# A change to a kernel

A Trainium2 kernel in raw Bass. Each change is traced through the code before it is run; then its result is given, and at the end why.

## The inputs

From the reference program:

~~~python
D_MODEL = 1024
BATCH = 1
SEQ = 512
DEPTH = 1
DEC_BATCH = 8
DEC_SEQ = 8
PAST_LEN = 4096
PAGE_SIZE = 128
N_META = 16
SSD_INNER = 2 * D_MODEL
SSD_HEAD_DIM = 64
SSD_HEADS = SSD_INNER // SSD_HEAD_DIM
SSD_GROUPS = 4
SSD_HPG = SSD_HEADS // SSD_GROUPS
SSD_STATE = 128
SSD_CONV = 4
SSD_CONV_DIM = SSD_INNER + 2 * SSD_GROUPS * SSD_STATE
SSD_CHUNK = 128
SC_WIDTH = D_MODEL
SC_CONV = 3
N_EGROUPS = 4
EXPERTS_PER_GROUP = 8
N_EXPERTS = N_EGROUPS * EXPERTS_PER_GROUP
TOP_K = 2
D_EXPERT = D_MODEL // 4
EPS = 1e-6
COL_SIZES = (SSD_INNER, SSD_CONV_DIM, SSD_HEADS, SC_WIDTH, SC_WIDTH, SC_WIDTH, D_MODEL, D_MODEL)
IN_COLS = sum(COL_SIZES)
kernel_name = 'hybrid_ssd_shortconv_hiermoe_step'
~~~

The reference program's inputs, by name, type and shape:

~~~text
x_prompt: float32 [1, 512, 1024]
x_sample: float32 [8, 8, 1024]
state_ssm: float32 [1, 8, 32, 64, 128]
state_ssd_conv: float32 [1, 8, 3, 3072]
state_short_conv: float32 [1, 8, 2, 1024]
meta_tokens: float32 [16, 1024]
ln1_w: float32 [1, 1024]
w_in: float32 [1, 1024, 10272]
ssd_conv_w: float32 [1, 4, 3072]
ssd_conv_b: float32 [1, 3072]
ssd_dt_bias: float32 [1, 32]
ssd_A_log: float32 [1, 32]
ssd_D: float32 [1, 32]
ssd_norm_w: float32 [1, 2048]
w_ssd_out: float32 [1, 2048, 1024]
sc_conv_w: float32 [1, 3, 1024]
w_sc_out: float32 [1, 1024, 1024]
w_o: float32 [1, 1024, 1024]
ln2_w: float32 [1, 1024]
w_rg: float32 [1, 1024, 4]
b_rg: float32 [1, 4]
w_re: float32 [1, 1024, 32]
b_re: float32 [1, 32]
w_gate: float32 [1, 4, 8, 1024, 256]
w_up: float32 [1, 4, 8, 1024, 256]
w_down: float32 [1, 4, 8, 256, 1024]
final_norm_w: float32 [1024]
~~~

## The kernel

This version passes the check below. Parts that the changes do not touch are left out, as marked.

~~~python
import concourse.bass as bass
from concourse import mybir
from contextlib import ExitStack
F32 = mybir.dt.float32
F32R = mybir.dt.float32r
I32 = mybir.dt.int32
ALU = mybir.AluOpType
ACT = mybir.ActivationFunctionType
AX = mybir.AxisListType
P = 128
D = 1024
DEPTH_K = D // P
N_META, SEQ = 16, 512
TP = N_META + SEQ
NSEQ, SLEN = 8, 8
TS = NSEQ * SLEN
T = TP + TS
TILES = 5
ROWS = [P] * 4 + [T - 4 * P]
LASTP = TP - 4 * P
HALF = TP // 2
HEADS, HD, NST, GROUPS = 32, 64, 128, 4
HPG = HEADS // GROUPS
INNER = HEADS * HD
GW = INNER // GROUPS
GK = GW // P
CONV = INNER + 2 * GROUPS * NST
XT_TILES = CONV // P
COL_Z, COL_X = 0, INNER
COL_DT = COL_X + CONV
COL_SB = COL_DT + HEADS
COL_SC, COL_SH = COL_SB + D, COL_SB + 2 * D
COL_GSSD, COL_GSC = COL_SB + 3 * D, COL_SB + 4 * D
XH, SH = 3, 2
XROW, SROW = XH + SLEN, SH + SLEN
XPAD, SPAD = XH + TP + NSEQ * XROW, SH + TP + NSEQ * SROW
XCONV, SCONV = XPAD - XH, SPAD - SH
NEG, NE, EPG, FE = 4, 32, 8, 256
FK = FE // P
CAP = 96
ROUNDS = -(-(T - CAP) // CAP)
SLOTS = CAP * (1 + ROUNDS)
EPS = 1e-6
TAIL = XH * (1 + NSEQ)
STAIL = SH * (1 + NSEQ)
BLK = 8 * P
PAIRS, MAIN = NE // 2, 64
OVER = CAP - MAIN
DUMP, NO_TOKEN = T, 2048
UNROLL = 4
def tok(i):
    return slice(i * P, i * P + ROWS[i])
def build(nc, ins, outs):
    ctx = ExitStack()
    with ctx:
        def sem(name):
            return ctx.enter_context(nc.semaphore(name))
        def sb(name, shape, dt=F32):
            return ctx.enter_context(nc.sbuf_tensor(name, shape, dt))[tuple(slice(None) for _ in shape)]
        def bank(name, shape):
            return ctx.enter_context(nc.psum_tensor(name, shape, F32))[tuple(slice(None) for _ in shape)]
        ident = sb("ident", [P, P])
        m_le = sb("m_le", [P, P])
        m_gt = sb("m_gt", [P, P])
        ones = sb("ones", [P, P])
        R4 = ROWS[4]
        m_le4 = sb("m_le4", [R4, R4])
        m_gt4 = sb("m_gt4", [R4, R4])
        m_blk4 = sb("m_blk4", [R4, R4])
        eps = sb("eps", [P, 1])
        stat = sb("stat", [P, 4, TILES])
        svec = sb("svec", [P, 8, 20])
        dnv = sb("dnv", [P, 16, 2])
        xvec = sb("xvec", [P, XT_TILES, 29])
        xtail = sb("xtail", [P, XT_TILES, TAIL])
        stail = sb("stail", [P, 8, STAIL])
        dt_, da = sb("dt", [P, TILES, HEADS]), sb("da", [P, TILES, HEADS])
        e_acum, dte, dec = (sb(n, [P, TILES, HEADS]) for n in ("e_acum", "dte", "dec"))
        sdec = sb("sdec", [R4, HEADS])
        dg = sb("dg", [P, GK, 2])
        BIG, RING, AREA = 40 * T, 6 * BLK, 19852
        with (nc.sbuf_tensor("big", [P, BIG], F32) as big, nc.sbuf_tensor("ring", [P, RING], F32) as ring,
              nc.sbuf_tensor("area", [P, AREA], F32) as area):
            big, ring, area = big[:, :], ring[:, :], area[:, :]
        h_parts, _, u_parts = sb("h_parts", [P, 16 * T], F32R), sb("merged_place", [P, 8 * T]), sb("u_parts", [P, 16 * T], F32R)
        ring_parts, area_parts = sb("ring_parts", [P, RING], F32R), sb("area_parts", [P, AREA], F32R)
        def rows_at(where, at, k):
            return where[:, at:at + k * T].rearrange("p (k t) -> p k t", k=k)
        hT_hi, hT_lo = rows_at(h_parts, 0, 8), rows_at(h_parts, 8 * T, 8)
        mT = rows_at(big, 16 * T, 8)
        hT = mT
        sco_hi, sco_lo = rows_at(u_parts, 0, 8), rows_at(u_parts, 8 * T, 8)
        uT, uT_hi = rows_at(big, 24 * T, 16), rows_at(area_parts, 2048, 16)
        uT_lo = rows_at(u_parts, 0, 16)
        def carve(at, shape, area=area, size=AREA):
            n = 1
            for s in shape:
                n *= s
            v = area[:, at:at + n]
            assert at + n <= size, (at, n)
            if len(shape) == 2:
                v = v.rearrange("p (a b) -> p a b", a=shape[0])
            if len(shape) == 3:
                v = v.rearrange("p (a b c) -> p a b c", a=shape[0], b=shape[1])
            return v, at + n
# ... lines 106 to 123 left out
        WDT = 8 * HEADS
        wdt_hi, wdt_lo = (area_parts[:, so + n * (WDT + P):so + (n + 1) * (WDT + P)] for n in range(2))
        dt_rows, _ = carve(so + 2 * (WDT + P), [T])
        xdt, o = carve(0, [2, GW])
        xte, o = carve(o, [2, GW])
        xT, o = carve(o, [GK, T])
        bT, o = carve(o, [T])
        cT, o = carve(o, [T])
        sz, o = carve(o, [GK, T])
        raw, o = carve(o, [2, XPAD])
        h0T_more, _ = carve(o, [2, GW])
        cv, o = carve(o, [2, XPAD])
        rbuf, o = carve(o, [2, 4 * P])
        bmask, _ = carve(o - 8 * P, [NSEQ, NST])
        wts, o = carve(o, [2, 4 * P])
        rms, _ = carve(o, [T])
        ytok, o = carve(o, [GW])
        cbm, o = carve(o, [P])
        hs, o = carve(o, [GK, NSEQ, NST])
        h0T, o = carve(o, [2, GW])
        st_at = o
        st, o = carve(o, [GW])
        cmask, o = carve(o, [10 * R4])
        btok, o = carve(o, [2, NST])
        df, o = carve(o, [GK, NSEQ])
        dx = xdt[:, 1, :]
        sq = xT
        sg, _ = carve(0, [3, T])
        sg_more, _ = carve(st_at, [2, T])
        WE = 3 * 2048
        tails, _ = carve(16 * T, [CONV + D], big, BIG)
# ... lines 155 to 163 left out
        before, b = carve(b, [TILES - 1, NE], big, B5)
# ... lines 165 to 188 left out
        tok_of, _ = carve(24 * T, [2 * TILES, NE], big, B5)
# ... lines 190 to 213 left out
        def expert_slot(u):
            v = ring[:, 0:WE] if u == 3 else area[:, u * WE:(u + 1) * WE]
            return (v[:, 0:2048].rearrange("p (k f) -> p k f", k=8), v[:, 2048:4096].rearrange("p (k f) -> p k f", k=8),
                    v[:, 4096:6144].rearrange("p (k f) -> p k f", k=FK))
        wexp = [expert_slot(u) for u in range(UNROLL)]
        h2_rows = nc.dram_tensor("h2_rows", [T, D], F32).ap()
        id_tab = nc.dram_tensor("id_tab", [NE * SLOTS, 1], F32).ap()
        y_sum = nc.dram_tensor("y_sum", [DUMP + 1, D], F32).ap()
        y_half = y_sum.rearrange("r (h c) -> (r h) c", h=2)
        y_later = nc.dram_tensor("y_later", [NE * ROUNDS * CAP, D], F32).ap()
# ... lines 224 to 228 left out
        pool_chain, dve_chain, act_chain = sem("pool_chain"), sem("dve_chain"), sem("act_chain")
# ... lines 230 to 237 left out
        h_hi, h_lo, s_sco, s_sz, u_hi, u_lo = (sem(n) for n in ("h_hi", "h_lo", "s_sco", "s_sz", "u_hi", "u_lo"))
# ... lines 239 to 246 left out
        p_so, so_out, s_uz, s_sq, p_gn, s_rm, s_so = (
            sem(n) for n in ("p_so", "so_out", "s_uz", "s_sq", "p_gn", "s_rm", "s_so"))
        p_tl, s_tl, tails_out = sem("p_tl"), sem("s_tl"), sem("tails_out")
        s_un = sem("s_un")
# ... lines 251 to 266 left out
        def s_block(turn, b):
            return turn * 6 + b, turn * 3 + b // 2, b % 2, turn * 3 + b // 2
        def o1_block(f, b):
            return f * 2 + (24 + b), f + 12, b % 2, f + 12
        def g_block(turn, b):
            return turn * 10 + (40 + b), turn * 5 + (20 + b // 2), b % 2, turn * 5 + (20 + b // 2)
        def gate_block(n):
            at, q = (80 + n, n) if n < 4 else (76 + n + 4 * (n // 2), 2 + n + 2 * (n // 2 - 2))
            return at, at // 2, q % 2, 40 + q // 2
        def mix_block(f, h):
            at, q = (84, 90, 96, 100)[f // 2] + f % 2 * 2 + h, (4, 8, 12, 14)[f // 2] + f % 2
            return at, at // 2, q % 2, 40 + q // 2
        def gate_at(n):
            return sg[:, n % 4, :] if n % 4 < 2 else sg_more[:, n % 4 - 2, :]
        BLOCKS = 104
        held = {}
        def hold(eng, s, value):
            eng.wait_ge(s, value)
            eng.sem_inc(held[id(eng)], 1)
        STATE_ORDER = (2, 6, 0, 3, 7, 1, 4, 5)
        STATE_ROUNDS = ((2, 6), (0, 3, 7), (1, 4), (5,))
        def h0_at(b):
            j = STATE_ORDER.index(b)
            return h0T[:, j % 4, :] if j % 4 < 2 else h0T_more[:, j % 4 - 2, :]
        def strip_of(b):
            return slice(0, 32) if b < 2 else slice(32, 64) if b < 6 else slice(64, R4)
        def hs_tiles(k):
            last = (pT, pO)[k % 2]
            return ((slice(32, 64), slice(2, 6), acc[k % 2][:, 1, :]), (slice(0, 32), slice(0, 2), acc[k % 2][:, 0, 256:512]),
                    (slice(64, R4), slice(6, 8), last[:, 0:256]))
        def conv_tile(turn, c):
            return turn + (20 if c == 0 else 16) if c < 2 else turn * GK + (c - 2)
        def chain(eng, s, start, turn=0, per_turn=0):
            k = [0]
            def link(instr):
                k[0] += 1
                instr.then_inc(s, 1)
                eng.wait_ge(s, turn * per_turn + (start + k[0]))
                if per_turn:
                    assert k[0] <= per_turn, "per_turn"
            link.count = k
            return link
        def halves(v):
            return v[:, 0:TP].rearrange("p (a b) -> p a b", a=2), v[:, TP:T]
        def pad_parts(v, hist, row):
            a = v[:, hist:hist + TP].rearrange("p (a b) -> p a b", a=2)
            b = v[:, hist + TP:hist + TP + NSEQ * row].rearrange("p (s c) -> p s c", c=row)
            return a, b[:, :, hist:row]
        def conv_parts(v, hist, row):
            a = v[:, 0:TP].rearrange("p (a b) -> p a b", a=2)
            b = v[:, hist + TP:hist + TP + NSEQ * row].rearrange("p (s c) -> p s c", c=row)
            return a, b[:, :, 0:SLEN]
        def acc_parts(a):
            return a[:, :, 0:HALF], a[:, 1, HALF:HALF + TS]
        seqs = "p (s c) -> p s c"
        def cols(w, at, n):
            c = slice(at, at + n) if isinstance(at, int) else bass.ds(at, n)
            return w[:, c].rearrange("(k p) f -> p k f", p=P)
        def w_in_cols(at, n):
            return cols(ins["w_in"][0], at, n)
        block = ctx.enter_context(nc.Block())
        @block.sync
        def _(sp):
# ... lines 330 to 338 left out
            def load_block(where, b, src):
                n = where[0]
                hold(sp, lo_done, n + 1)
                sp.dma_start(w_raw[b % 2], src).then_inc(raw_in[b % 2], 16)
# ... lines 343 to 364 left out
            def load_cb(g):
                load_block(g_block(g, 0), 0, w_in_cols(g * P + (COL_X + INNER + GROUPS * NST), P))
                load_block(g_block(g, 1), 1, w_in_cols(g * P + (COL_X + INNER), P))
            def load_gates(first, count):
                for n in range(first, first + count):
                    load_block(gate_block(n), n, w_in_cols(COL_GSSD + n * P, P))
# ... lines 371 to 415 left out
            def load_expert(e, u, done_sem):
                for part, w in zip(wexp[u], (wg, wu, wd)):
                    src = w[bass.ds(e, 1)].rearrange("o p k f -> (o p) k f")
                    sp.dma_start(part, src).then_inc(done_sem, 16)
            def expert_of(n):
                return n // 16 * 16 + n % 2 * EPG + n // 2 % EPG
            def load_gate_up(n):
                for part, w in zip(wexp[n % 4][0:2], (wg, wu)):
                    sp.dma_start(part, w[expert_of(n)]).then_inc(gu_in[n // 2 % 2], 16)
            def load_down(n):
                sp.dma_start(wexp[n % 4][2], wd[expert_of(n)]).then_inc(dn_in[n // 2 % 2], 16)
# ... lines 427 to 450 left out
            with sp.If(n_most > CAP):
                sp.wait_ge(r_tab, 16 * 2 * TILES)
                with sp.Fori(0, NE) as e:
                    with sp.Fori(0, ROUNDS) as r:
                        n = e * ROUNDS + r
                        hold(sp, f_out, n * 16 + 1)
                        load_expert(e, 0, f_w)
                        sp.dma_start(idf[:, :], id_tab[bass.ds(e * SLOTS + r * CAP + CAP, CAP), :]).then_inc(f_id, 16)
            yp, ys = outs[0][0], outs[1].rearrange("b s d -> (b s) d")
            for i in range(TILES):
# ... lines 461 to 469 left out
            sp.wait_ge(tails_out, 16 * 4)
        def pe_block(pe, where, b, hi, lo, first=True, last=True, part=None):
            n_, _, a, ause = where
            s = b % 2
            if part in (None, 0):
                pe.wait_ge(lo_done, n_ + 3)
                if first:
                    pe.wait_ge(acc_free[a], ause + 1)
            m = None
            for k in range(8):
                for w, x in ((w_hi, hi), (w_hi, lo), (w_lo, hi)):
                    for h in (range(2) if part is None else (part,)):
                        n = HALF if h == 0 else T - HALF
                        m = nc.tensor.matmul(acc[a][:, h, 0:n], w[s][:, k, :], x[:, k, h * HALF:h * HALF + n],
                                             start=first and k == 0 and w is w_hi and x is hi,
                                             stop=last and k == 7 and w is w_lo)
            if part in (None, 1):
                m.then_inc(w_done, 1)
        @block.tensor
        def _(pe):
# ... lines 490 to 521 left out
            def vectors(at, bank_):
                for k in range(12):
                    m = nc.tensor.transpose(bank_[:, 29 * k:29 * k + 29], v3[0:29, (at + k) * P:(at + k + 1) * P], ident[0:29, 0:29])
                m.then_inc(s_vtr, 1)
            vectors(0, pY)
            def o1_turn(f):
                pe_block(pe, o1_block(f, 0), 0, hT_hi, hT_lo)
                pe.wait_ge(s_sco, 8)
                pe_block(pe, o1_block(f, 1), 1, sco_hi, sco_lo)
# ... lines 531 to 541 left out
            for i in range(TILES):
# ... lines 543 to 548 left out
                nc.tensor.matmul(pY[:, 320 + i * 32:352 + i * 32], ones[0:last_prompt, :], da[0:last_prompt, i, :],
                                 start=True, stop=True)
            nc.tensor.matmul(pS[0:R4, 0:HEADS], m_blk4[:, :], da[0:R4, 4, :], start=True, stop=True).then_inc(s_cum, 1)
            with pe.Fori(2, 8) as f:
                o1_turn(f)
            pe.wait_ge(s_dta, 7)
            pe_block(pe, g_block(0, 0), 0, hT_hi, hT_lo)
            with pe.Fori(0, GROUPS) as g:
# ... lines 557 to 559 left out
                pe.wait_ge(s_silu, g * 6 + 8)
                pe.wait_ge(s_rm, g + 1)
                for i in range(TILES):
                    r = ROWS[i]
# ... lines 564 to 570 left out
                    for q in range(2):
# ... lines 572 to 577 left out
                        nc.tensor.matmul(pS[0:r, 0:4 * r], gt[0:r, 0:r], rbuf[0:r, q, 0:4 * r],
                                         start=True, stop=True).then_inc(p_seg, 1)
                    pe.wait_ge(s_cb, g * 5 + (i + 1))
                    pe.wait_ge(s_bt, g * 5 + (i + 1))
                    if i < 4:
                        nc.tensor.matmul(pO[0:r, :], cT[:, tok(i)], st, start=True, stop=True).then_inc(p_yo, 1)
                    else:
                        pe.wait_ge(s_xd, g * 5 + 5)
# ... lines 586 to 593 left out
                        def h0_transpose(j):
                            if j >= 4:
                                pe.wait_ge(s_h0, g * 8 + (j - 3))
                            for k in range(GK):
                                m = nc.tensor.transpose(acc[j % 4 // 2][:, j % 2, k * P:(k + 1) * P],
                                                        hs[:, k, STATE_ORDER[j], :], ident[:, :])
                            m.then_inc(p_h0, 1)
                        def state_round(n):
                            for b in STATE_ROUNDS[n]:
                                s = strip_of(b)
                                at = (b + 1) * R4 + s.start
                                m = nc.tensor.matmul(pO[s, :], cmask[:, at:at + s.stop - s.start], h0_at(b),
                                                     start=b in (2, 6), stop=b in (1, 5, 7))
                            m.then_inc(p_yb, 1)
                        for j in range(4):
                            h0_transpose(j)
                        pe.wait_ge(s_cm, g + 1)
                        nc.tensor.matmul(pO[0:32, :], cmask[:, 0:32], st, start=True, stop=False)
                        pe.wait_ge(s_h0, g * 8 + 2)
                        state_round(0)
# ... lines 614 to 626 left out
                    for h in range(HPG):
                        m = nc.tensor.matmul(pY[0:r, h * HD:(h + 1) * HD], wts[0:r, h // 4, (h % 4) * r:(h % 4 + 1) * r],
                                             xdt[0:r, i % 2, h * HD:(h + 1) * HD], start=True, stop=True)
                    m.then_inc(p_y, 1)
                    kk = r if i < 4 else LASTP
                    pe.wait_ge(s_exp, g * 10 + (2 * i + 3))
                    nc.tensor.matmul(pS[:, :], btok[0:kk, i % 2, :], xte[0:kk, i % 2, :], start=True, stop=True
                                     ).then_inc(p_sn, 1)
                    if i == 4:
# ... lines 636 to 638 left out
                        def state_update(k):
                            for rows, seqs_, out in hs_tiles(k):
                                m = nc.tensor.matmul(out, xte[rows, 0, k * P:(k + 1) * P], bmask[rows, seqs_, :],
                                                     start=True, stop=True)
                            m.then_inc(p_hs, 1)
                        state_update(0)
                        state_update(1)
                    pe.wait_ge(s_y2, g * 5 + (i + 2))
                    for k in range(GK):
                        m = nc.tensor.transpose(pY[:, k * P:k * P + r], ytok[0:r, k * P:(k + 1) * P], ident[0:r, 0:r])
                    m.then_inc(p_yt, 1)
                pe.wait_ge(s_st, g * 6 + 6)
                for k in range(GK):
                    m = nc.tensor.transpose(pS[:, k * P:(k + 1) * P], st[:, k * P:(k + 1) * P], ident[:, :])
                m.then_inc(p_so, 1)
                for k in range(2, GK):
                    pe.wait_ge(s_hs, g * 4 + (k - 1))
                    state_update(k)
                pe.wait_ge(s_hs, g * 4 + 3)
                pe_block(pe, g_block(g, 10), 10, hT_hi, hT_lo)
                pe.wait_ge(s_hs, g * 4 + 4)
                pe.wait_ge(s_so, g + 1)
                pe.wait_ge(s_sq, g + 1)
                for h, pb in ((0, pT), (1, pS)):
                    n = HALF if h == 0 else T - HALF
                    for k in range(GK):
                        m = nc.tensor.matmul(pb[:, 0:n], ones[:, :], sq[:, k, h * HALF:h * HALF + n],
                                             start=k == 0, stop=k == GK - 1)
                m.then_inc(p_gn, 1)
            for n in range(1, 4):
                pe_block(pe, gate_block(n), n, hT_hi, hT_lo)
            for f in range(8):
                for h in range(2):
                    pe.wait_ge(h_lo, TILES + 1)
                    pe.wait_ge(u_lo, 1 + 2 * h)
                    pe_block(pe, mix_block(f, h), h, uT_hi[:, 8 * h:8 * h + 8, :], uT_lo[:, 8 * h:8 * h + 8, :],
                             first=h == 0, last=h == 1)
                if f in (1, 3):
                    for n in range(f + 3, f + 5):
                        pe_block(pe, gate_block(n), n, hT_hi, hT_lo)
            pe.wait_ge(o_m, 16)
            for h in range(2):
                pe.wait_ge(wo_in[h], 16)
                for i in range(TILES):
# ... lines 683 to 685 left out
                    for k in range(8):
                        if n == 0 and k == 7:
                            pe.wait_ge(o_m, 17)
                        m = nc.tensor.matmul(acc[n % 4 // 2][0:ROWS[i], n % 2, :], mT[:, k, tok(i)], wo[h][:, k, :],
# ... lines 690 to 693 left out
            def logits(i):
                r = ROWS[i]
                pe.wait_ge(r_h2T, i + 1)
                for k in range(8):
                    m = nc.tensor.matmul(pY[0:r, i * 36:i * 36 + 36], h2T[:, i % 2, k, 0:r], router_w[:, k, :],
                                         start=k == 0, stop=k == 7)
                m.then_inc(r_lg, 1)
# ... lines 701 to 731 left out
            def of_pairs(x, j):
                return x.rearrange("p (a j e) -> p a j e", a=2, j=2)[:, :, j, :]
# ... lines 734 to 743 left out
            nc.tensor.matmul(pY[:, 192:192 + NE], ones[:, :], before[:, TILES - 2, :], start=True, stop=False)
            nc.tensor.matmul(pY[:, 192:192 + NE], ones[0:R4, :], mm[0:R4, TILES - 1, :], start=False, stop=True).then_inc(r_pos, 1)
            def to_rows(u, s):
                for k in range(8):
                    m = nc.tensor.transpose(acc[0][:, k // 4, (k % 4) * CAP:(k % 4 + 1) * CAP],
                                            xe[u][0:CAP, k:D:8], ident[0:CAP, 0:CAP])
                m.then_inc(s, 1)
            def gate_up(u, uu, bank_, s):
                for n, w in ((0, wexp[u][0]), (1, wexp[u][1])):
                    for ft in range(FK):
                        for k in range(8):
                            m = nc.tensor.matmul(bank_[:, (n * FK + ft) * CAP:(n * FK + ft + 1) * CAP],
                                                 w[:, k, ft * P:(ft + 1) * P], xeT[uu][:, k, :], start=k == 0, stop=k == 7)
                m.then_inc(s, 1)
            def down(u, uu, banks_, s):
                for h in range(2):
                    for ft in range(FK):
                        m = nc.tensor.matmul(banks_[h], gs[uu][:, ft, :], wexp[u][2][:, ft, h * 512:(h + 1) * 512],
                                             start=ft == 0, stop=ft == FK - 1)
                m.then_inc(s, 1)
            down_banks = [(acc[1][0:CAP, 0, :], acc[1][0:CAP, 1, :]), (pY[0:CAP, :], pO[0:CAP, :])]
            def gate_up_w(e, k):
                w = ring[:, 0:WE] if e % 4 == 3 else area[:, e % 4 * WE:(e % 4 + 1) * WE]
                return w[:, 0:2 * 2048].rearrange("p (n k f) -> p n k f", n=2, k=8)[:, :, k, :]
            def main_of(j):
                return slice(MAIN * j, MAIN * j + MAIN)
            def over_of(q):
                return slice(OVER * q, OVER * q + OVER)
            def turn_main(p):
                pe.wait_ge(xe_in[p % 2], 32 * (p // 2 + 1))
                if p >= 1:
                    pe.wait_ge(m_xe, 2 * (p - 1) + 1)
                for k in range(8):
                    m = nc.tensor.transpose(acc[0][:, k // 4, (k % 4) * P:(k % 4 + 1) * P], xe_main[p % 2][:, k:D:8], ident[:, :])
                m.then_inc(m_tr, 1)
            def turn_over(p):
                if p >= 1:
                    pe.wait_ge(m_xe, 2 * (p - 1) + 2)
                for k in range(8):
                    m = nc.tensor.transpose(pY[:, k * 2 * OVER:(k + 1) * 2 * OVER], xe_over[p % 2][:, k:D:8],
                                            ident[0:2 * OVER, 0:2 * OVER])
                m.then_inc(m_tr, 1)
# ... lines 786 to 839 left out
                def down_main():
                    for h in range(2):
                        for ft in range(FK):
                            for j in range(2):
                                m = nc.tensor.matmul(acc[1][main_of(j), h, :], hT_main[:, ft, main_of(j)],
                                                     wexp[(2 * p + j) % 4][2][:, ft, h * 512:(h + 1) * 512],
                                                     start=ft == 0, stop=ft == FK - 1)
                    m.then_inc(m_dn, 1)
                def down_over():
                    pe.wait_ge(m_hc, 2 * p + 2)
                    for ft in range(FK):
                        for q in range(4):
                            j, h = q % 2, q // 2
                            m = nc.tensor.matmul(pS[over_of(q), :], hT_over[:, ft, over_of(j)],
                                                 wexp[(2 * p + j) % 4][2][:, ft, h * 512:(h + 1) * 512],
                                                 start=ft == 0, stop=ft == FK - 1)
                    m.then_inc(m_dn, 1)
# ... lines 857 to 883 left out
        def _(dve):
# ... lines 885 to 894 left out
            def to_features(i):
                dve.wait_ge(s_htr, i + 1)
                a = acc[i % 2].rearrange("p a (c b) -> p (a c) b", b=P)
                v.tensor_tensor(hT[:, :, tok(i)], a[:, :, 0:ROWS[i]],
                                svec[:, :, 19:20].broadcast_to([P, 8, ROWS[i]]), ALU.mult).then_inc(s_hT, 1)
# ... lines 900 to 919 left out
            with dve.Fori(0, 4) as t:
                link2 = chain(dve, dve_chain, start, t, 10)
                for j in range(2):
# ... lines 923 to 950 left out
                    dve.wait_ge(acc_free[ba], bause + 2)
                    of = lambda x: x[:, bass.ds(t * 2 + j, 1), :].rearrange("p a b -> p (a b)")
                    link2(v.tensor_copy(of(sco_hi), s_o[:, j, :]))
                    v.tensor_tensor(of(sco_lo), s_o[:, j, :], of(sco_hi).bitcast(F32), ALU.subtract).then_inc(s_sco, 1)
                assert link2.count[0] == 10, link2.count
            start += 4 * 10
            dve.wait_ge(s_vtr, 2)
            v.tensor_copy(dnv.rearrange("p a b -> p (a b)"), pO[:, 160:192]).then_inc(s_vcp, 1)
            def o1_turn(f):
                use, _, a, ause = o1_block(f, 1)
                dve.wait_ge(o_sg, f + 1)
                dve.wait_ge(w_done, use + 2)
                a0, a1 = acc_parts(acc[a])
                g0, g1 = halves(sg[:, 0, :])
                m0, m1_ = halves(mT[:, bass.ds(f, 1), :].rearrange("p a b -> p (a b)"))
                v.tensor_tensor(m0, a0, g0, ALU.mult)
                v.tensor_tensor(m1_, a1, g1, ALU.mult).then_inc(acc_free[a], 1)
                dve.wait_ge(acc_free[a], ause + 2)
                dve.sem_inc(o_m, 1)
            o1_turn(0)
            link = chain(dve, dve_chain, start)
            dve.wait_ge(s_vtr, 4)
            for h, bank_ in ((0, pY), (1, pS)):
# ... lines 974 to 984 left out
            link(v.tensor_tensor(ab, ab, z_, ALU.add))
            link(v.reciprocal(ab, ab))
            dve.wait_ge(s_dta, 2)
            link(v.tensor_tensor(l_, l_, ab, ALU.mult))
            link(v.tensor_tensor(l_, l_, z_, ALU.add))
            link(v.tensor_tensor(l_, l_, e_, ALU.mult))
            flat = dt_.rearrange("p i h -> p (i h)")
            link(v.scalar_tensor_tensor(flat, x_, 0.0, l_, ALU.max, ALU.add))
            dve.wait_ge(s_dta, 3)
            v.scalar_tensor_tensor(da[:, :, :], dt_[:, :, :], -1.0, ea.unsqueeze(1).broadcast_to([P, TILES, HEADS]),
                                   ALU.mult, ALU.mult).then_inc(s_dtv, 1)
            o1_turn(1)
            dve.wait_ge(s_dta, 5)
            link(v.tensor_tensor(dte[:, :, :], dte[:, :, :], dt_[:, :, :], ALU.mult))
            start += link.count[0]
            with dve.Fori(2, 8) as f:
                o1_turn(f)
            with dve.Fori(0, GROUPS) as g:
                link = chain(dve, dve_chain, start, g, 25)
                link(v.tensor_copy(dg[:, :, :], dnv[:, bass.ds(g * GK, GK), :]))
                v.memset(st, 0.0).then_inc(s_st, 1)
                for c in range(6):
                    _, _, a, ause = g_block(g, c)
                    dve.wait_ge(acc_free[a], ause + 2)
                    dve.wait_ge(s_hist, g * 6 + (c + 1))
                    dve.wait_ge(s_silu, g * 6 + (c + 1))
                    w = xvec[:, bass.ds(conv_tile(g, c), 1), 0:4]
                    o_ = cv[:, c % 2, 0:XCONV]
                    link(v.tensor_scalar(o_, raw[:, c % 2, 0:XCONV], w[:, 0, 0:1], None, ALU.mult))
                    for n in range(1, 4):
                        x = v.scalar_tensor_tensor(o_, raw[:, c % 2, n:n + XCONV], w[:, 0, n:n + 1], o_, ALU.mult, ALU.add)
                        if n < 3:
                            link(x)
                    x.then_inc(s_cvd, 1)
                for i in range(TILES):
                    r = ROWS[i]
                    heads = bass.ds(g * HPG, HPG)
                    def per_head(src, n=HD):
                        return src[0:r, i, heads].unsqueeze(2).broadcast_to([r, HPG, n])
# ... lines 1024 to 1056 left out
                    v.tensor_tensor(st, st, pS[:, :], ALU.add).then_inc(s_st, 1)
                    if i == 4:
                        for k in range(GK):
                            dve.wait_ge(p_hs, g * 4 + (k + 1))
                            dve.wait_ge(s_hd, g * 4 + (k + 1))
                            h_k = hs[:, k, :, :].rearrange("p s n -> p (s n)")
                            first, last = h_k[:, 0:6 * NST], h_k[:, 6 * NST:]
                            v.tensor_tensor(first, first, acc[k % 2].rearrange("p a b -> p (a b)")[:, 256:1024], ALU.add)
                            v.tensor_tensor(last, last, (pT, pO)[k % 2][:, 0:256], ALU.add).then_inc(s_hs, 1)
                    dve.wait_ge(p_yt, g * 5 + (i + 1))
                    for k in range(GK):
                        u_k = uT[:, bass.ds(g * GK + k, 1), tok(i)].rearrange("p a b -> p (a b)")
                        x = v.scalar_tensor_tensor(u_k, xT[:, k, tok(i)], dg[:, k, 0:1], pY[:, k * P:k * P + r],
                                                   ALU.mult, ALU.add)
                    x.then_inc(s_u, 1)
                dve.wait_ge(s_sz, g + 1)
                dve.wait_ge(s_u, g * 5 + 6)
                u_g = uT[:, bass.ds(g * GK, GK), :]
                v.tensor_tensor(u_g, u_g, sz, ALU.mult).then_inc(s_uz, 1)
                dve.wait_ge(s_rm, g + 2)
                link(v.reciprocal(rms, rms))
                for k in range(GK):
                    u_k = uT[:, bass.ds(g * GK + k, 1), :].rearrange("p a b -> p (a b)")
                    x = v.scalar_tensor_tensor(u_k, u_k, dg[:, k, 1:2], rms, ALU.mult, ALU.mult)
                x.then_inc(s_un, 1)
                dve.wait_ge(s_un, g + 1)
                assert link.count[0] == 25, link.count
            start += GROUPS * 25
            for c in range(1, 4):
                u_c = uT[:, 4 * c:4 * c + 4, :]
                dve.wait_ge(u_hi, c + 1)
                v.tensor_tensor(uT_lo[:, 4 * c:4 * c + 4, :], u_c, uT_hi[:, 4 * c:4 * c + 4, :].bitcast(F32), ALU.subtract
                                ).then_inc(u_lo, 1)
            link = chain(dve, dve_chain, start)
            for f in range(8):
                use, _, a, ause = mix_block(f, 1)
                dve.wait_ge(o_sg, f + 9)
                dve.wait_ge(w_done, use + 2)
                a0, a1 = acc_parts(acc[a])
                g0, g1 = halves(gate_at(f))
                p0, p1 = halves(sg[:, 2, :])
                link(v.tensor_tensor(p0, a0, g0, ALU.mult))
                v.tensor_tensor(p1, a1, g1, ALU.mult).then_inc(acc_free[a], 1)
                dve.wait_ge(acc_free[a], ause + 2)
                link(v.tensor_tensor(mT[:, f, :], mT[:, f, :], sg[:, 2, :], ALU.add))
                dve.sem_inc(o_m, 1)
            start += 8 * 2
            link = chain(dve, dve_chain, start)
            def normed_row(i):
                r = ROWS[i]
                dve.wait_ge(r_sd, i + 1)
                link(v.reciprocal(stat[0:r, 2, i:i + 1], stat[0:r, 1, i:i + 1]))
                if i >= 2:
                    dve.wait_ge(r_tr, i - 1)
                    dve.wait_ge(h2_out[i % 2], 16 * (i // 2))
                v.scalar_tensor_tensor(h2[0:r, i % 2, :], x2[0:r, i, :], stat[0:r, 2, i:i + 1], ln2b[0:r, :],
                                       ALU.mult, ALU.mult).then_inc(r_h2, 1)
# ... lines 1114 to 1117 left out
            for h in range(2):
                for i in range(TILES):
# ... lines 1120 to 1123 left out
                    v.tensor_tensor(row, row, acc[n % 4 // 2][0:r, n % 2, :], ALU.add).then_inc(r_x2, 1)
                    if h == 1 and i in (2, 3):
                        normed_row(i - 2)
            for i in range(TILES):
# ... lines 1128 to 1142 left out
            def wide(x, n):
                return x.unsqueeze(2).broadcast_to([P, TILES, n])
            def first_of(out, values, best, n, ramp_, tmp, tmpmax):
                link(v.tensor_tensor(out, values, wide(best, n), ALU.is_equal))
                link(v.tensor_tensor(tmp, out, ramp_.unsqueeze(1).broadcast_to([P, TILES, n]), ALU.mult))
                link(v.tensor_reduce(tmpmax, tmp, AX.X, ALU.max))
                link(v.tensor_tensor(out, tmp, wide(tmpmax, n), ALU.is_equal))
# ... lines 1150 to 1266 left out
            def finish(i):
                r = ROWS[i]
                dve.wait_ge(z_sd, i + 1)
                link(v.reciprocal(stat[0:r, 2, i:i + 1], stat[0:r, 1, i:i + 1]))
                v.scalar_tensor_tensor(x2[0:r, i, :], x2[0:r, i, :], stat[0:r, 2, i:i + 1], fnb[0:r, :],
                                       ALU.mult, ALU.mult).then_inc(z_y, 1)
# ... lines 1273 to 1275 left out
        def _(act):
# ... lines 1277 to 1286 left out
            def root(i, x, scratch, s_out):
                r = ROWS[i]
                link(a_.activation(scratch[0:r, :], x, ACT.Square, accum_out=stat[0:r, 0, i:i + 1]))
                a_.activation(stat[0:r, 1, i:i + 1], stat[0:r, 0, i:i + 1], ACT.Sqrt, bias=eps[0:r, :], scale=1.0 / D
                              ).then_inc(s_out, 1)
# ... lines 1292 to 1296 left out
            def split_hi(where, b, ahead=2):
                n, half, _, _ = where
                act.wait_ge(raw_in[b % 2], half * 16 + 8 * ahead + 16)
                a_.activation(w_hi[b % 2], w_raw[b % 2], ACT.Copy).then_inc(hi_done, 1)
            def h_split(i):
                act.wait_ge(s_hT, i + 1)
                a_.activation(hT_hi[:, :, tok(i)], hT[:, :, tok(i)], ACT.Copy).then_inc(h_hi, 1)
# ... lines 1304 to 1325 left out
            def gate_of(where, to, read):
                _, _, a, ause = where
                act.wait_ge(o_m, read)
                a0, a1 = acc_parts(acc[a])
                g0, g1 = halves(to)
                a_.activation(g0, a0, ACT.Sigmoid)
                a_.activation(g1, a1, ACT.Sigmoid).then_inc(acc_free[a], 1)
                act.wait_ge(acc_free[a], ause + 2)
                act.sem_inc(o_sg, 1)
            def o1_turn(f):
                for b in range(2):
                    use, _, a, ause = o1_block(f, b)
                    act.wait_ge(w_done, use + 2)
                    split_hi(o1_block(f, b), b)
                    if b == 0:
                        gate_of(o1_block(f, 0), sg[:, 0, :], f + 1)
            act.wait_ge(s_dtmm, 1)
            a_.activation(dt_rows[0:HEADS, 0:HALF], pT[0:HEADS, 0:HALF], ACT.Copy)
            a_.activation(dt_rows[0:HEADS, HALF:T], pS[0:HEADS, 0:T - HALF], ACT.Copy).then_inc(s_dtrow, 1)
            o1_turn(0)
            x_, ab, e_, u_, l_, z_ = (dtw[:, n, :] for n in range(6))
# ... lines 1347 to 1357 left out
            a_.activation(sdec[:, :], pS[0:R4, 0:HEADS], ACT.Exp).then_inc(s_dta, 1)
            with act.Fori(2, 8) as f:
                o1_turn(f)
            act.wait_ge(w_done, g_block(0, 0)[0] + 2)
            split_hi(g_block(0, 0), 0)
            with act.Fori(0, GROUPS) as g:
                def silu(c):
                    act.wait_ge(s_cvd, g * 6 + (c + 3))
                    dst = cT if c == 0 else bT if c == 1 else xT[:, c - 2, :]
                    bias = xvec[:, bass.ds(conv_tile(g, c), 1), 4:5].rearrange("p a b -> p (a b)")
                    v0, v1_ = conv_parts(cv[:, c % 2, :], XH, XROW)
                    d0, d1 = halves(dst)
                    a_.activation(d0, v0, ACT.Silu, bias=bias)
                    a_.activation(d1.rearrange(seqs, c=SLEN), v1_, ACT.Silu, bias=bias).then_inc(s_silu, 1)
                def z_gate(k):
                    use, _, a, ause = g_block(g, 6 + k)
                    act.wait_ge(w_done, use + 2)
                    split_hi(g_block(g, 6 + k), k)
                    a0, a1 = acc_parts(acc[a])
                    d0, d1 = halves(sz[:, k, :])
                    a_.activation(d0, a0, ACT.Copy)
                    a_.activation(d1, a1, ACT.Copy).then_inc(acc_free[a], 1)
                for c in range(6):
                    use, _, a, ause = g_block(g, c)
                    act.wait_ge(w_done, use + 2)
                    if c >= 1:
                        split_hi(g_block(g, c), c)
                    act.wait_ge(s_tail, g * 6 + (c + 1))
                    act.wait_ge(s_cvd, g * 6 + (c + 1))
                    a0, a1 = acc_parts(acc[a])
                    d0, d1 = pad_parts(raw[:, c % 2, :], XH, XROW)
                    a_.activation(d0, a0, ACT.Copy)
                    a_.activation(d1, a1.rearrange(seqs, c=SLEN), ACT.Copy).then_inc(acc_free[a], 1)
                    for n in ((), (), (0, 1), (2,), (3,), (4,))[c]:
# ... lines 1392 to 1413 left out
                act.wait_ge(acc_free[0], g * 5 + 26)
                a_.activation(sz, sz, ACT.Silu).then_inc(s_sz, 1)
                act.wait_ge(p_so, g + 1)
                a_.activation(s_so_buf, pS[:, :], ACT.Copy).then_inc(s_so, 1)
                act.wait_ge(s_so, g + 1)
                dst = outs[2][0, 0].rearrange("h p n -> (h p) n")[bass.ds(g * GW, GW), :]
                act.dma_start(dst.rearrange("(k p) n -> p k n", p=P), s_so_buf.rearrange("p (k n) -> p k n", k=GK)
                              ).then_inc(so_out, 16)
                act.wait_ge(s_uz, g + 1)
                u_g = uT[:, bass.ds(g * GK, GK), :]
                a_.activation(sq, u_g, ACT.Square).then_inc(s_sq, 1)
                act.wait_ge(w_done, g_block(g, 10)[0] + 2)
                split_hi(g_block(g, 10), 10)
                act.wait_ge(p_gn, g + 1)
                a_.activation(rms[:, 0:HALF], pT[:, 0:HALF], ACT.Sqrt, bias=eps[:, :], scale=1.0 / GW)
                a_.activation(rms[:, HALF:T], pS[:, 0:T - HALF], ACT.Sqrt, bias=eps[:, :], scale=1.0 / GW).then_inc(s_rm, 1)
            act.wait_ge(s_tail, GROUPS * 6 + 2)
            def after(where, n, slot):
                act.wait_ge(w_done, where[0] + 2)
                if where[0] + 2 < BLOCKS:
                    split_hi(where, slot)
                if n is not None:
                    gate_of(where, gate_at(n), 9 if n < 4 else n + 6)
            for c in range(4):
                act.wait_ge(s_un, c + 1)
                a_.activation(uT_hi[:, 4 * c:4 * c + 4, :], uT[:, 4 * c:4 * c + 4, :], ACT.Copy).then_inc(u_hi, 1)
                if c == 1:
                    gate_of(gate_block(0), gate_at(0), 9)
                if c >= 1:
                    after(gate_block(c), c, c)
            for f in range(8):
                if f == 5:
                    act.wait_ge(hs_out, 64 * GROUPS + 1)
                    act.wait_ge(so_out, 16 * GROUPS + 1)
                    act.dma_start(wo[0], cols(ins["w_o"][0], 0, 512)).then_inc(wo_in[0], 16)
                for h in range(2):
                    after(mix_block(f, h), None, h)
                if f in (1, 3):
                    for n in range(f + 3, f + 5):
                        after(gate_block(n), n, n)
# ... lines 1454 to 1476 left out
            def pair_main(p):
                act.wait_ge(m_tr, 2 * p + 1)
                a_.activation(pair_xT[p % 2][:, :, 0:2 * MAIN], acc[0].rearrange("p a (k c) -> p (a k) c", k=4), ACT.Copy
                              ).then_inc(m_xe, 1)
            def pair_over(p):
                act.wait_ge(m_tr, 2 * p + 2)
                a_.activation(pair_xT[p % 2][:, :, 2 * MAIN:], pY.rearrange("p (k c) -> p k c", k=8), ACT.Copy
                              ).then_inc(m_xe, 1)
# ... lines 1485 to 1497 left out
            with act.If(n_most > CAP):
                with act.Fori(0, NE) as e:
                    with act.Fori(0, ROUNDS) as r:
# ... lines 1501 to 1506 left out
                        act.wait_ge(f_ye, n + 1)
                        act.dma_start(y_later[bass.ds(n * CAP, CAP), :], ye[0][0:CAP, :]).then_inc(f_out, 16)
                        act.wait_ge(f_out, n * 16 + 17)
            act.wait_ge(f_skip, 1)
# ... lines 1511 to 1514 left out
        def _(pool):
# ... lines 1516 to 1525 left out
            def select(out, in_, pattern, base, mult, op=ALU.is_ge, fill=0.0):
                link(gp.affine_select(out=out, in_=in_, pattern=pattern, compare_op=op, fill=fill, base=base,
                                      channel_multiplier=mult))
# ... lines 1529 to 1539 left out
            def split_lo(where, b, ahead=2):
                pool.wait_ge(hi_done, where[0] + (ahead + 1))
                gp.tensor_tensor(w_lo[b % 2], w_raw[b % 2], w_hi[b % 2].bitcast(F32), ALU.subtract).then_inc(lo_done, 1)
# ... lines 1543 to 1590 left out
                def history(c):
                    hold(pool, s_cvd, g * 6 + (c + 1))
                    f = bass.ds(conv_tile(g, c), 1)
                    rows = raw[:, c % 2, XH + TP:XPAD].rearrange("p (s c) -> p s c", c=XROW)
                    gp.tensor_copy(rows[:, :, 0:XH], xvec[:, f, 5:29].rearrange("p a (s c) -> p (a s) c", c=XH)
                                   ).then_inc(s_hist, 1)
                def tail(c):
                    _, _, a, ause = g_block(g, c)
                    hold(pool, acc_free[a], ause + 2)
                    f = bass.ds(conv_tile(g, c), 1)
                    rows = raw[:, c % 2, XH + TP:XPAD].rearrange("p (s c) -> p s c", c=XROW)
                    gp.tensor_copy(xtail[:, f, 0:XH].rearrange("p a b -> p (a b)"), raw[:, c % 2, TP:TP + XH])
                    gp.tensor_copy(xtail[:, f, XH:TAIL].rearrange("p a (s c) -> p (a s) c", c=XH), rows[:, :, SLEN:XROW]
                                   ).then_inc(s_tail, 1)
# ... lines 1605 to 1612 left out
                def decays(i, q):
                    r = ROWS[i]
                    le = m_le if i < 4 else m_le4
                    hold(pool, p_seg, g * 10 + (2 * i + q + 1))
                    gp.tensor_tensor(rbuf[0:r, q, 0:4 * r].rearrange("p (h c) -> p h c", h=4),
                                     le[0:r, 0:r].unsqueeze(1).broadcast_to([r, 4, r]),
                                     da[0:r, i, bass.ds(g * HPG + 4 * q, 4)].unsqueeze(2).broadcast_to([r, 4, r]),
                                     ALU.mult).then_inc(s_r, 1)
# ... lines 1621 to 1646 left out
            pool.wait_ge(u_hi, 1)
            gp.tensor_tensor(uT_lo[:, 0:4, :], uT[:, 0:4, :], uT_hi[:, 0:4, :].bitcast(F32), ALU.subtract).then_inc(h_lo, 1)
            for n in range(81, BLOCKS - 2):
                split_lo((n, n // 2), n)
# ... lines 1651 to 1675 left out
            def gather(p):
                for x, index in ((xe_main, gid_main), (xe_over, gid_over)):
                    pool.indirect_dma_start(x[p % 2], None, h2_rows[:, :],
                                            bass.IndirectOffsetOnAxis(ap=index[:, p:p + 1], axis=0),
                                            bounds_check=T - 1, oob_is_err=False).then_inc(xe_in[p % 2], 16)
            gather(0)
            gather(1)
# ... lines 1683 to 1686 left out
            for p in range(PAIRS):
# ... lines 1688 to 1693 left out
                for n, (to, index, of, bound) in enumerate(results if p < PAIRS - 1 else results[::-1]):
# ... lines 1695 to 1697 left out
                    pool.indirect_dma_start(to[:, :], bass.IndirectOffsetOnAxis(ap=index[:, p:p + 1], axis=0), of, None,
                                            bounds_check=bound, oob_is_err=False, compute_op=ALU.add).then_inc(ye_out[p % 2], 16)
            pool.wait_ge(m_end, 1)
            n_most = pool.value_load(most[0:1, 0:1], min_val=0, max_val=T)
            with pool.If(n_most > CAP):
# ... lines 1703 to 1707 left out
                with pool.Fori(0, NE) as e:
                    with pool.Fori(0, ROUNDS) as r:
# ... lines 1710 to 1713 left out
                        pool.indirect_dma_start(xe[0][0:CAP, :], None, h2_rows[:, :],
                                                bass.IndirectOffsetOnAxis(ap=idx[0:CAP, 0:1], axis=0)).then_inc(f_x, 16)
                        hold(pool, f_x, n * 16 + 16)
                pool.wait_ge(f_out, 16 * NE * ROUNDS + 1)
# ... lines 1718 to 1724 left out
NAMES = ["x_prompt", "x_sample", "state_ssm", "state_ssd_conv", "state_short_conv", "meta_tokens", "ln1_w", "w_in",
         "ssd_conv_w", "ssd_conv_b", "ssd_dt_bias", "ssd_A_log", "ssd_D", "ssd_norm_w", "w_ssd_out", "sc_conv_w",
         "w_sc_out", "w_o", "ln2_w", "w_rg", "b_rg", "w_re", "b_re", "w_gate", "w_up", "w_down", "final_norm_w"]
OUTS = [(1, SEQ, D), (NSEQ, SLEN, D), (1, 1, HEADS, HD, NST), (1, 1, XH, CONV), (1, 1, SH, D),
        (1, NSEQ, HEADS, HD, NST), (1, NSEQ, XH, CONV), (1, NSEQ, SH, D)]
def kernel(**inputs):
# ... lines 1731 to 1735 left out
    for n in NAMES:
        a = np.ascontiguousarray(inputs[n])
        arrays["in_" + n] = a
        ins[n] = nc.dram_tensor("in_" + n, a.shape, mybir.dt.from_np(a.dtype), kind="ExternalInput").ap()
    for i, s in enumerate(OUTS):
        outs.append(nc.dram_tensor(f"out_{i}", s, F32, kind="ExternalOutput").ap())
# ... lines 1742 to 1745 left out
~~~

## The check

Each version is built for the chip and then run in the instruction-level simulator with its race detector on. The run must end, and the outputs must be finite and agree with the reference within bounds. A version can fail by a data race, a semaphore race, a deadlock, NaN or inf, wrong values, a read of memory that it has not written, or a refusal by the build. The simulator fills memory that was never written with NaN and refuses most reads of bytes that still belong to an earlier tile.

## Change 1, to the kernel above

~~~diff
--- before.py
+++ after.py
@@ -78,6 +78,7 @@
         e_acum, dte, dec = (sb(n, [P, TILES, HEADS]) for n in ("e_acum", "dte", "dec"))
         sdec = sb("sdec", [R4, HEADS])
         dg = sb("dg", [P, GK, 2])
+        dgn = sb("dgn", [P, GK, 1])
         BIG, RING, AREA = 40 * T, 6 * BLK, 19852
         with (nc.sbuf_tensor("big", [P, BIG], F32) as big, nc.sbuf_tensor("ring", [P, RING], F32) as ring,
               nc.sbuf_tensor("area", [P, AREA], F32) as area):
@@ -136,7 +137,7 @@
         rbuf, o = carve(o, [2, 4 * P])
         bmask, _ = carve(o - 8 * P, [NSEQ, NST])
         wts, o = carve(o, [2, 4 * P])
-        rms, _ = carve(o, [T])
+        rms = sz[:, GK - 1, :]
         ytok, o = carve(o, [GW])
         cbm, o = carve(o, [P])
         hs, o = carve(o, [GK, NSEQ, NST])
@@ -658,12 +659,10 @@
                 pe_block(pe, g_block(g, 10), 10, hT_hi, hT_lo)
                 pe.wait_ge(s_hs, g * 4 + 4)
                 pe.wait_ge(s_so, g + 1)
-                pe.wait_ge(s_sq, g + 1)
+                pe.wait_ge(s_sq, 2 * g + 2)
                 for h, pb in ((0, pT), (1, pS)):
                     n = HALF if h == 0 else T - HALF
-                    for k in range(GK):
-                        m = nc.tensor.matmul(pb[:, 0:n], ones[:, :], sq[:, k, h * HALF:h * HALF + n],
-                                             start=k == 0, stop=k == GK - 1)
+                    m = nc.tensor.matmul(pb[:, 0:n], ones[:, :], sq[:, 0, h * HALF:h * HALF + n], start=True, stop=True)
                 m.then_inc(p_gn, 1)
             for n in range(1, 4):
                 pe_block(pe, gate_block(n), n, hT_hi, hT_lo)
@@ -999,8 +998,19 @@
             start += link.count[0]
             with dve.Fori(2, 8) as f:
                 o1_turn(f)
-            with dve.Fori(0, GROUPS) as g:
-                link = chain(dve, dve_chain, start, g, 25)
+            def norm_tiles(g, ks):
+                for k in ks:
+                    u_k = uT[:, bass.ds(g * GK + k, 1), :].rearrange("p a b -> p (a b)")
+                    x = v.scalar_tensor_tensor(u_k, u_k, dgn[:, k, :], rms, ALU.mult, ALU.mult)
+                return x
+            def norm_root(g, link):
+                link(v.tensor_copy(dgn[:, :, :], dnv[:, bass.ds(g * GK, GK), 1:2]))
+                dve.wait_ge(s_rm, g + 2)
+                link(v.reciprocal(rms, rms))
+            def norm_end(g):
+                norm_tiles(g, (2, 3)).then_inc(s_un, 1)
+                dve.wait_ge(s_un, g + 2)
+            def scan_turn(g, link, first):
                 link(v.tensor_copy(dg[:, :, :], dnv[:, bass.ds(g * GK, GK), :]))
                 v.memset(st, 0.0).then_inc(s_st, 1)
                 for c in range(6):
@@ -1069,19 +1079,32 @@
                         x = v.scalar_tensor_tensor(u_k, xT[:, k, tok(i)], dg[:, k, 0:1], pY[:, k * P:k * P + r],
                                                    ALU.mult, ALU.add)
                     x.then_inc(s_u, 1)
+                    if i == 0 and not first:
+                        norm_root(g - 1, link)
+                        norm_tiles(g - 1, (0, 1))
+                    if i == 1 and not first:
+                        norm_end(g - 1)
                 dve.wait_ge(s_sz, g + 1)
                 dve.wait_ge(s_u, g * 5 + 6)
                 u_g = uT[:, bass.ds(g * GK, GK), :]
                 v.tensor_tensor(u_g, u_g, sz, ALU.mult).then_inc(s_uz, 1)
-                dve.wait_ge(s_rm, g + 2)
-                link(v.reciprocal(rms, rms))
-                for k in range(GK):
-                    u_k = uT[:, bass.ds(g * GK + k, 1), :].rearrange("p a b -> p (a b)")
-                    x = v.scalar_tensor_tensor(u_k, u_k, dg[:, k, 1:2], rms, ALU.mult, ALU.mult)
-                x.then_inc(s_un, 1)
-                dve.wait_ge(s_un, g + 1)
-                assert link.count[0] == 25, link.count
-            start += GROUPS * 25
+                dve.wait_ge(s_sq, 2 * g + 1)
+                link(v.tensor_tensor(sq[:, 0:2, :], sq[:, 0:2, :], sq[:, 2:4, :], ALU.add))
+                v.tensor_tensor(sq[:, 0, :], sq[:, 0, :], sq[:, 1, :], ALU.add).then_inc(s_sq, 1)
+            dve.sem_inc(s_un, 1)
+            link = chain(dve, dve_chain, start)
+            scan_turn(0, link, True)
+            start += link.count[0]
+            with dve.Fori(1, GROUPS) as g:
+                link = chain(dve, dve_chain, start - 27, g, 27)
+                scan_turn(g, link, False)
+                assert link.count[0] == 27, link.count
+            start += (GROUPS - 1) * 27
+            link = chain(dve, dve_chain, start)
+            norm_root(GROUPS - 1, link)
+            norm_tiles(GROUPS - 1, (0, 1))
+            norm_end(GROUPS - 1)
+            start += link.count[0]
             for c in range(1, 4):
                 u_c = uT[:, 4 * c:4 * c + 4, :]
                 dve.wait_ge(u_hi, c + 1)
@@ -1373,6 +1396,8 @@
                     use, _, a, ause = g_block(g, 6 + k)
                     act.wait_ge(w_done, use + 2)
                     split_hi(g_block(g, 6 + k), k)
+                    if k == GK - 1:
+                        act.wait_ge(s_un, g + 1)
                     a0, a1 = acc_parts(acc[a])
                     d0, d1 = halves(sz[:, k, :])
                     a_.activation(d0, a0, ACT.Copy)
@@ -1435,7 +1460,7 @@
                 if n is not None:
                     gate_of(where, gate_at(n), 9 if n < 4 else n + 6)
             for c in range(4):
-                act.wait_ge(s_un, c + 1)
+                act.wait_ge(s_un, c + 2)
                 a_.activation(uT_hi[:, 4 * c:4 * c + 4, :], uT[:, 4 * c:4 * c + 4, :], ACT.Copy).then_inc(u_hi, 1)
                 if c == 1:
                     gate_of(gate_block(0), gate_at(0), 9)
~~~

### Trace

1. The hunks in order.
   - New SBUF tensor `dgn` [P, 4, 1].
   - `rms` moves from the carve after `wts` to `sz[:, 3, :]`.
   - PE waits `s_sq` at 2g+2, and does one matmul per half from `sq[:, 0]` into pT and pS.
   - DVE: group g's norm is split into `norm_root`, `norm_tiles` and `norm_end`, run in turn g+1 after tiles 0 and 1. Two adds fold `sq`. Turn 0 is peeled, the loop runs 1..3, and the last norm follows it. `s_un` gets one extra increment.
   - ACT: `z_gate(3)` waits `s_un` g+1.
   - ACT: the `uT_hi` loop waits `s_un` c+2.

2. `dgn` costs 16 bytes per partition, so space growth is negligible. `link(v.tensor_copy(dgn..., dnv[:, ds, 1:2]))` writes it before `norm_tiles` reads `dgn[:, k, :]` as a [P, 1] scalar, and the link waits for it. The next overwrite comes after `dve.wait_ge(s_un, g + 2)`, which follows the last reader. Both copy operands are [P, 4, 1].

3. Chain counts. The old turn had 25 links: 1 for `dg`, 18 for the convolution, 1 reciprocal, so 5 in the left-out tile lines. The new first turn has 1+18+5+1 = 25. Later turns add the `dgn` copy and the reciprocal, giving 27, which matches the assert. With `start` = S+25 after turn 0, g=1 waits for 27+(S+25-27+k) = S+25+k; g=3 adds 54. After the loop, `start` grows by 81. The counts agree.

4. `s_sq`. In group 0, ACT's Square makes it 1, DVE waits for 1, links the first add, and its second add makes it 2. PE waits for 2. In group 3 the values are 7 and 8. Can ACT's next increment overtake DVE's? ACT's next Square follows `p_gn`, which PE raises after seeing 2g+2. No two increments compete.

5. The fold's values: sq0+=sq2 and sq1+=sq3, then sq0+=sq1. The ones matmul sums partitions of the full four-tile sum, as the old accumulation did. Each half is start and stop in its own bank, with 296 columns each. Later silu writes to `xT` (the bytes of `sq`) come after ACT's `p_gn` wait. This is sound.

6. `s_un`. `dve.sem_inc(s_un, 1)` makes it 1; `norm_end(0)` makes it 2, `norm_end(2)` 4 and `norm_end(3)` 5. In group 0, `z_gate(3)` waits for 1. In group 3 it waits for 4, meaning `norm_end(2)`, issued by DVE after tile 1 of turn 3. Could that deadlock? The place of `z_gate(3)` in ACT's order is left out. PE's block 9 must precede it, and that block's place is also left out, so nothing printed shows a cycle.

7. `rms` inside the scan. ACT writes group g's root after `p_gn`, hence after `s_uz`, when DVE has finished reading `sz`. DVE reads `rms` during tiles 0 and 1 of turn g+1. `z_gate(0..2)` write tiles 0..2 of `sz` only, and `z_gate(3)` is held until `norm_end(g)`. That reuse is closed.

8. Removing the end-of-turn wait on `s_rm` lets DVE begin the next turn early. Does `memset(st)` meet PE's transposes of `st`? DVE has waited `s_sq` at 2g+1, and ACT reached that Square only after `act.wait_ge(p_so, g + 1)`. The transposes are done. The next turn's `cv` writes wait for `acc_free` of the new block, which ACT raises after writing `raw`, later in its order than the previous Square. That also closes.

9. The bytes of the new `rms` after the scan. The carve is: xdt 0..1024, xte to 2048, xT 2048..4416, bT to 5008, cT to 5600, `sz` 5600..7968. Tile 3 of `sz` is 7376..7968. The old `rms` began at 12492: raw from 7968 to 9206, cv to 10444, rbuf to 11468, wts to 12492.

10. `uT_hi = rows_at(area_parts, 2048, 16)` spans 2048..11520. `area_parts` is allocated after `big`, `ring` and `area` have left their `with`, with matching sizes (16T+8T+16T for `big`, then RING and AREA), so it occupies the bytes of `area`. The old `rms` lay beyond 11520. The new one lies within. The part written for c is 2048+2368c onward:
   - c=0: 2048..4416 (xT)
   - c=1: 4416..6784 (bT, cT, the first two tiles of `sz`)
   - c=2: 6784..9152, containing all of 7376..7968
   - c=3: 9152..11520

11. Does anything order ACT's c=2 write after the last reads of `rms`? ACT waits `s_un` at c+2 = 4, which `norm_end(2)` reaches in turn 3 after tile 1. Group 3's norm is issued after the loop: `dve.wait_ge(s_rm, 5)`, then `reciprocal(rms, rms)`, then four `scalar_tensor_tensor` reading `rms`. Its increment to 5 is awaited only by c=3.

12. Indirect orders before c=2, tested one by one.
   - ACT's own sqrt into `rms` comes before in ACT's order but says nothing of DVE's reads.
   - `s_tail` comes from the Pool's tail copies.
   - `gate_of(gate_block(0), ..., 9)` waits `o_m` at 9. `o1_turn(0)` waits for 1 with index 0, and the eight o1 turns have supplied the rest before the scan; the next increment belongs to the mix loop, where DVE comes after the norm.
   - `after(gate_block(1), 1, 1)` waits `w_done` at 83. PE's block 81 waits `lo_done` and `acc_free`. Pool's `lo_done` for 81 needs `u_hi` 1, from ACT's c=0, which needs only `s_un` 2, and `hi_done`, from ACT. `acc_free` at this point comes from ACT's gates; DVE's mix increments come later. PE's `p_gn` precedes `s_rm` and so cannot cover DVE's norm.
   - `raw_in` is SP's load, which holds on `lo_done`; some SP lines are left out, but the printed load path has no term from DVE's last norm.

   None of these reaches DVE's final `norm_end`.

13. The result is a write by ACT on 7376..7968, unordered with DVE's reciprocal write and the four reads. The engines are independent and only semaphores order them, as the Trainium skill's architecture overview states. In time, DVE probably finishes during PE's block 81, so the values may well come out right; a race detector does not need the bad timing to occur. Waiting c+2 was enough for `uT` itself, but c=2 now also overwrites `rms`, which needs 5.

14. The other `uT_hi` parts: c=0 overwrites `sq` after `p_gn`. c=1 overwrites the first two `sz` tiles after `s_uz`, and `bT`/`cT` after the scan's readers. c=3 waits for the last norm. In-place `uT_lo` for c≥1 follows DVE's norms in order; Pool's part 0 waits `u_hi` 1, whose producer waited for `norm_end(0)`. These hold.

15. Weighing: counts, folding, `dgn` and the scan's reuse of `sz[:, 3]` hold, and no printed line gives a deadlock or bad value. The single finding is the moved `rms` under `uT_hi` part 2, guarded by `s_un` 4 while its last user signals 5. The forecast is a data race between ACT's `uT_hi` copy for c=2 and DVE's norm of group 3.

Verdict before the run: it fails with a data race (chance of passing: 7 in 100).

### Result

The version failed with a data race.

~~~text
RaceCondition: Single-core race (core 0)
WRITE(area_parts) without proper synchronization with prior op READ(area) which is DVE instruction #565, but this WRITE is only synchronized with DVE instructions through #559.
Prior Instruction I-6898 : DVE TensorScalarPtr out=[dt.float32@big_set+23088:[[23680, 128], [1, 592]]] in=[dt.float32@big_set+23088:[[23680, 128], [1, 592]], dt.float32@dgn_set+3:[[4, 128], [1, 1]], dt.float32@area_set+7376:[[19852, 128], [1, 592]]] op0=AluOpType.mult reverse0=False op1=AluOpType.mult reverse1=False apply_transpose=False is_tensor_scalar_addr=False is_scalar_tensor_tensor=True is_tensor_tensor_scan=False negate_second_output=False  update:S[s_un]++1
Current Instruction I-8089 : ACT Activation wait:S[s_un]>=4 out=[dt.float32r@area_parts_set+6784:[[19852, 128], [1, 2368]]] in=[dt.float32@big_set+18944:[[23680, 128], [1, 2368]], 0, 1, 0] func=ActivationFunctionType.Copy  update:S[u_hi]++1
~~~

## Trying a fix

Steps 10 to 13 found this. ACT's I-8089 writes 2368 columns of `area_parts` from 6784 after `S[s_un]>=4`; DVE's last norm, instruction #565, reads `rms` at 7376. The repair must make c=2 wait for 5, that reader's own increment.

~~~diff
--- before.py
+++ after.py
@@ -1461,5 +1461,5 @@
                     gate_of(where, gate_at(n), 9 if n < 4 else n + 6)
             for c in range(4):
-                act.wait_ge(s_un, c + 2)
+                act.wait_ge(s_un, (2, 3, 5, 5)[c])
                 a_.activation(uT_hi[:, 4 * c:4 * c + 4, :], uT[:, 4 * c:4 * c + 4, :], ACT.Copy).then_inc(u_hi, 1)
                 if c == 1:
~~~

With 5 awaited, every read and the reciprocal of `rms` end before ACT's c=2 write; c=0 and c=1 touch no byte of it, and c=3 already waited for 5. The final norm needs only `s_rm` 5, which ACT raises before this loop, so the longer wait closes no printed cycle. No count, chain or space total changes. What remains is a later fault that the race hid, or one in left-out lines. Chance of passing: 90 in 100.

The patched version passed the check.

The pass confirms that awaiting 5 before part c=2 cures the fault, in the simulator; the patched version was not run on a chip. It adds a true completion order for `rms`, not a quieter check. It gives up the overlap of ACT's c=2 copy with group 3's norm, and keeps the deferred norm, the fold and the moved `rms`. No other printed place needs the mend.

## Why change 1 failed

Engines are ordered only by semaphores, as the Trainium skill's architecture overview states. Before the change `rms` lay past the end of `uT_hi`, so a wait per group sufficed. The unordered pair exists on a chip too, where `rms` could be overwritten before use; the damage depends on timing and was not run.

The trace in hindsight. Steps 9 to 12 decided it: the carve sums and the span of c=2 recount correctly, and the search for an indirect order ends in the right conclusion.

Three details are false. Step 5 says "with 296 columns each"; HALF is 528 // 2 = 264, so the halves have 264 and 328 columns. Each still fits one bank, so its finding stands.

Step 12 says that the `lo_done` PE's block 81 waits for needs `u_hi` 1. Pool's `split_lo` for n = 81, the first after `pool.wait_ge(u_hi, 1)`, waits `hi_done` at 84, which is ACT's `split_hi` for `gate_block(1)`. ACT issues that only after `w_done` 83, when block 81 is done, so it serves block 83 (`ahead=2`). Block 81's split comes earlier and needs no `u_hi`. Fewer orders than the step lists leave its conclusion standing.

Step 11 says that the increment to 5 is awaited only by c=3. DVE awaits it too, in `norm_end(3)`, but that wait does not hold ACT, so the finding stands.

Steps 3 and 6 leaned on left-out lines: the five tile links were inferred, and the place of `z_gate(3)` was unseen. The patched version changes only the `s_un` wait and passes, which settles in the simulator the doubts about the chain count, the fold, the early start of the next turn and a deadlock at `z_gate(3)`.

To carry over. When a buffer moves into bytes that a later alias overwrites part by part, compute which parts now cover it and check that the write of each is ordered, by its own wait or another path, after the buffer's last use, not just after its own source data is ready.
